# Placement of the mask-fill buffer used to build the neighbourhood-attention bias tables in DRAM

A Trainium2 kernel in Tile, reviewed for correctness before it was run.

## The reference

~~~python
import math
import jax, jax.numpy as jnp
from jax import lax
import numpy as np
D_MODEL = 1024
BATCH = 1
SEQ = 512
DEPTH = 2
GRID_W = 64
CTX_LEN = 256
N_MIXERS = 2
N_HEADS = 16
HEAD_DIM = D_MODEL // N_HEADS
NA_KH = 8
NA_KW = 16
SWA_KV_HEADS = 4
SWA_GROUP = N_HEADS // SWA_KV_HEADS
SWA_WINDOW = 128
SWA_BLOCK = 128
D_FF = 4 * D_MODEL
ROPE_BASE = 10000.0
NORM_EPS = 1e-6
NEG_INF = -1e30
N_NA_LAYERS = (DEPTH + 1) // 2
N_SWA_LAYERS = DEPTH // 2
kernel_name = "hybrid_natten_swa_prefix_dit"
def rms_norm(x, g):
    xf = x.astype(jnp.float32)
    y = xf * lax.rsqrt(jnp.mean(xf * xf, axis=-1, keepdims=True) + NORM_EPS)
    return (y * g.astype(jnp.float32)).astype(x.dtype)
def modulate(h, shift, scale):
    return h * (1 + scale) + shift
def squared_relu_mlp(h, w1, w2):
    return jnp.square(jax.nn.relu(h @ w1)) @ w2
def axial_rope_tables(L):
    t = jnp.arange(L, dtype=jnp.int32)
    row = (t // GRID_W).astype(jnp.float32)
    col = (t % GRID_W).astype(jnp.float32)
    n_freq = HEAD_DIM // 4
    inv = ROPE_BASE ** (-jnp.arange(n_freq, dtype=jnp.float32) / n_freq)
    ang = jnp.stack([row[:, None] * inv, col[:, None] * inv], axis=1)
    return jnp.cos(ang), jnp.sin(ang)
def apply_axial_rope(x, cos, sin):
    B, L, h, dh = x.shape
    xr = x.astype(jnp.float32).reshape(B, L, h, 2, 2, dh // 4)
    x1, x2 = xr[..., 0, :], xr[..., 1, :]
    cb = cos[None, :, None]
    sb = sin[None, :, None]
    out = jnp.stack([x1 * cb - x2 * sb, x1 * sb + x2 * cb], axis=-2)
    return out.reshape(B, L, h, dh).astype(x.dtype)
def context_attention(q, k, v, sink=None):
    B, C, KV, G, dh = q.shape
    s = jnp.einsum('bqkgd,bskd->bkgqs', q, k, preferred_element_type=jnp.float32) * (dh ** -0.5)
    if sink is not None:
        s_sink = jnp.broadcast_to(sink.reshape(1, KV, G, 1, 1).astype(jnp.float32), (B, KV, G, C, 1))
        s = jnp.concatenate([s, s_sink], axis=-1)
    p = jax.nn.softmax(s, axis=-1)[..., :C].astype(v.dtype)
    o = jnp.einsum('bkgqs,bskd->bqkgd', p, v)
    return o.reshape(B, C, KV * G * dh)
def neighborhood_attention(q, k, v, kc, vc, rpb):
    B, L, H, dh = q.shape
    rows = L // GRID_W
    kh = min(NA_KH, rows)
    kw = min(NA_KW, GRID_W)
    n_loc = kh * kw
    scale = dh ** -0.5
    qg = q.reshape(B, rows, GRID_W, H, dh)
    kg = k.reshape(B, rows, GRID_W, H, dh)
    vg = v.reshape(B, rows, GRID_W, H, dh)
    cols = jnp.arange(GRID_W)
    col_start = jnp.clip(cols - kw // 2, 0, GRID_W - kw)
    col_idx = col_start[:, None] + jnp.arange(kw)[None, :]
    col_off = col_idx - cols[:, None] + (NA_KW - 1)
    def one_row(r):
        r0 = jnp.clip(r - kh // 2, 0, rows - kh)
        k_rows = lax.dynamic_slice_in_dim(kg, r0, kh, axis=1)
        v_rows = lax.dynamic_slice_in_dim(vg, r0, kh, axis=1)
        k_win = k_rows[:, :, col_idx]
        v_win = v_rows[:, :, col_idx]
        q_row = lax.dynamic_index_in_dim(qg, r, axis=1, keepdims=False)
        s_loc = jnp.einsum('bqhd,bkqwhd->bhqkw', q_row, k_win,
                           preferred_element_type=jnp.float32) * scale
        row_off = r0 + jnp.arange(kh) - r + (NA_KH - 1)
        bias = rpb[:, row_off[:, None, None], col_off[None, :, :]]
        s_loc = s_loc + jnp.transpose(bias, (0, 2, 1, 3)).astype(jnp.float32)[None]
        s_ctx = jnp.einsum('bqhd,bchd->bhqc', q_row, kc,
                           preferred_element_type=jnp.float32) * scale
        s = jnp.concatenate([s_loc.reshape(B, H, GRID_W, n_loc), s_ctx], axis=-1)
        p = jax.nn.softmax(s, axis=-1).astype(v.dtype)
        p_loc = p[..., :n_loc].reshape(B, H, GRID_W, kh, kw)
        p_ctx = p[..., n_loc:]
        return (jnp.einsum('bhqkw,bkqwhd->bqhd', p_loc, v_win)
                + jnp.einsum('bhqc,bchd->bqhd', p_ctx, vc))
    out = lax.map(one_row, jnp.arange(rows))
    return jnp.transpose(out, (1, 0, 2, 3, 4)).reshape(B, L, H * dh)
def sliding_window_attention(q, k, v, kc, vc, sink):
    B, L, KV, G, dh = q.shape
    C = kc.shape[1]
    T = SWA_BLOCK
    nb = L // T
    scale = dh ** -0.5
    qb = q.reshape(B, nb, T, KV, G, dh)
    pad = jnp.zeros((B, T, KV, dh), k.dtype)
    kp = jnp.concatenate([pad, k, pad], axis=1)
    vp = jnp.concatenate([pad, v, pad], axis=1)
    rel = (jnp.arange(3 * T)[None, :] - T) - jnp.arange(T)[:, None]
    s_sink = jnp.broadcast_to(sink.reshape(1, KV, G, 1, 1).astype(jnp.float32), (B, KV, G, T, 1))
    def one_block(j):
        q_blk = lax.dynamic_index_in_dim(qb, j, axis=1, keepdims=False)
        k_blk = lax.dynamic_slice_in_dim(kp, j * T, 3 * T, axis=1)
        v_blk = lax.dynamic_slice_in_dim(vp, j * T, 3 * T, axis=1)
        kpos = (j - 1) * T + jnp.arange(3 * T)
        valid = (jnp.abs(rel) <= SWA_WINDOW) & ((kpos >= 0) & (kpos < L))[None, :]
        s_loc = jnp.einsum('bqkgd,bskd->bkgqs', q_blk, k_blk,
                           preferred_element_type=jnp.float32) * scale
        s_loc = jnp.where(valid, s_loc, NEG_INF)
        s_ctx = jnp.einsum('bqkgd,bckd->bkgqc', q_blk, kc,
                           preferred_element_type=jnp.float32) * scale
        s = jnp.concatenate([s_loc, s_ctx, s_sink], axis=-1)
        p = jax.nn.softmax(s, axis=-1).astype(v.dtype)
        return (jnp.einsum('bkgqs,bskd->bqkgd', p[..., :3 * T], v_blk)
                + jnp.einsum('bkgqc,bckd->bqkgd', p[..., 3 * T:3 * T + C], vc))
    out = lax.map(one_block, jnp.arange(nb))
    return jnp.transpose(out, (1, 0, 2, 3, 4, 5)).reshape(B, L, KV * G * dh)
def setup_inputs(seed: int = 0) -> dict:
    key = jax.random.key(seed)
    ks = jax.random.split(key, 24)
    f = jnp.float32
    d = D_MODEL
    kv_w = SWA_KV_HEADS * HEAD_DIM
    def nrm(k, shape, scale):
        return jax.random.normal(k, shape, f) * scale
    return {
        "x": nrm(ks[0], (BATCH, SEQ, d), 1.0),
        "c": nrm(ks[1], (BATCH, d), 1.0),
        "ctx": nrm(ks[2], (BATCH, CTX_LEN, d), 1.0),
        "c_ctx": nrm(ks[3], (d,), 1.0),
        "ada_w": nrm(ks[4], (DEPTH, d, 6 * d), 0.5 * d ** -0.5),
        "ada_b": nrm(ks[5], (DEPTH, 6 * d), 0.02),
        "g_mix": 1.0 + nrm(ks[6], (DEPTH, d), 0.02),
        "g_mlp": 1.0 + nrm(ks[7], (DEPTH, d), 0.02),
        "mlp_w1": nrm(ks[8], (DEPTH, d, D_FF), d ** -0.5),
        "mlp_w2": nrm(ks[9], (DEPTH, D_FF, d), D_FF ** -0.5),
        "na_wqkv": nrm(ks[10], (N_NA_LAYERS, d, 3 * d), d ** -0.5),
        "na_q_gain": 1.0 + nrm(ks[11], (N_NA_LAYERS, HEAD_DIM), 0.02),
        "na_k_gain": 1.0 + nrm(ks[12], (N_NA_LAYERS, HEAD_DIM), 0.02),
        "na_rpb": nrm(ks[13], (N_NA_LAYERS, N_HEADS, 2 * NA_KH - 1, 2 * NA_KW - 1), 0.1),
        "na_wo": nrm(ks[14], (N_NA_LAYERS, d, d), d ** -0.5),
        "swa_wqkv": nrm(ks[15], (N_SWA_LAYERS, d, d + 2 * kv_w), d ** -0.5),
        "swa_q_gain": 1.0 + nrm(ks[16], (N_SWA_LAYERS, HEAD_DIM), 0.02),
        "swa_k_gain": 1.0 + nrm(ks[17], (N_SWA_LAYERS, HEAD_DIM), 0.02),
        "swa_sink": nrm(ks[18], (N_SWA_LAYERS, N_HEADS), 0.5),
        "swa_wo": nrm(ks[19], (N_SWA_LAYERS, d, d), d ** -0.5),
    }
def reference(x, c, ctx, c_ctx, ada_w, ada_b, g_mix, g_mlp, mlp_w1, mlp_w2,
              na_wqkv, na_q_gain, na_k_gain, na_rpb, na_wo,
              swa_wqkv, swa_q_gain, swa_k_gain, swa_sink, swa_wo):
    B, L, D = x.shape
    C = ctx.shape[1]
    H, dh, KV, G = N_HEADS, HEAD_DIM, SWA_KV_HEADS, SWA_GROUP
    cos, sin = axial_rope_tables(L)
    silu_c = jax.nn.silu(c)
    silu_cc = jax.nn.silu(c_ctx)
    h_lat = x
    h_ctx = ctx
    for i in range(DEPTH):
        last = i == DEPTH - 1
        j = i // N_MIXERS
        mod_lat = (silu_c @ ada_w[i] + ada_b[i])[:, None, :]
        mod_ctx = (silu_cc @ ada_w[i] + ada_b[i])[None, None, :]
        sh1, sc1, ga1, sh2, sc2, ga2 = jnp.split(mod_lat, 6, axis=-1)
        csh1, csc1, cga1, csh2, csc2, cga2 = jnp.split(mod_ctx, 6, axis=-1)
        u_lat = modulate(rms_norm(h_lat, g_mix[i]), sh1, sc1)
        u_ctx = modulate(rms_norm(h_ctx, g_mix[i]), csh1, csc1)
        if i % N_MIXERS == 0:
            w = na_wqkv[j]
            ql, kl, vl = jnp.split((u_lat @ w).reshape(B, L, 3, H, dh), 3, axis=2)
            qc, kc, vc = jnp.split((u_ctx @ w).reshape(B, C, 3, H, dh), 3, axis=2)
            ql, kl, vl = ql[:, :, 0], kl[:, :, 0], vl[:, :, 0]
            qc, kc, vc = qc[:, :, 0], kc[:, :, 0], vc[:, :, 0]
            ql, qc = rms_norm(ql, na_q_gain[j]), rms_norm(qc, na_q_gain[j])
            kl, kc = rms_norm(kl, na_k_gain[j]), rms_norm(kc, na_k_gain[j])
            y_lat = neighborhood_attention(ql, kl, vl, kc, vc, na_rpb[j]) @ na_wo[j]
            if not last:
                y_ctx = context_attention(qc[:, :, :, None, :], kc, vc) @ na_wo[j]
        else:
            w = swa_wqkv[j]
            pl = u_lat @ w
            pc = u_ctx @ w
            kvw = KV * dh
            ql = pl[..., :D].reshape(B, L, H, dh)
            kl = pl[..., D:D + kvw].reshape(B, L, KV, dh)
            vl = pl[..., D + kvw:].reshape(B, L, KV, dh)
            qc = pc[..., :D].reshape(B, C, H, dh)
            kc = pc[..., D:D + kvw].reshape(B, C, KV, dh)
            vc = pc[..., D + kvw:].reshape(B, C, KV, dh)
            ql, qc = rms_norm(ql, swa_q_gain[j]), rms_norm(qc, swa_q_gain[j])
            kl, kc = rms_norm(kl, swa_k_gain[j]), rms_norm(kc, swa_k_gain[j])
            ql = apply_axial_rope(ql, cos, sin)
            kl = apply_axial_rope(kl, cos, sin)
            y_lat = sliding_window_attention(ql.reshape(B, L, KV, G, dh), kl, vl,
                                             kc, vc, swa_sink[j]) @ swa_wo[j]
            if not last:
                y_ctx = context_attention(qc.reshape(B, C, KV, G, dh), kc, vc,
                                          sink=swa_sink[j]) @ swa_wo[j]
        h_lat = h_lat + ga1 * y_lat
        h_lat = h_lat + ga2 * squared_relu_mlp(
            modulate(rms_norm(h_lat, g_mlp[i]), sh2, sc2), mlp_w1[i], mlp_w2[i])
        if not last:
            h_ctx = h_ctx + cga1 * y_ctx
            h_ctx = h_ctx + cga2 * squared_relu_mlp(
                modulate(rms_norm(h_ctx, g_mlp[i]), csh2, csc2), mlp_w1[i], mlp_w2[i])
    return h_lat
_drawn_inputs = setup_inputs
def setup_inputs(seed=0):
    import zlib
    import numpy as np
    out = dict(_drawn_inputs(seed))
    spreads = {}
    factors = {'g_mix': 8.0,
     'g_mlp': 4.422,
     'na_q_gain': 8.0,
     'na_k_gain': 8.0,
     'na_rpb': 8.0,
     'swa_q_gain': 8.0,
     'swa_k_gain': 8.0,
     'swa_sink': 8.0}
    for name, (base, spread) in spreads.items():
        noise = np.random.default_rng([zlib.crc32(name.encode()), seed]).standard_normal(out[name].shape)
        drawn = base * np.exp(spread * noise) if base else spread * noise
        out[name] = __import__('jax').numpy.asarray(drawn.astype(out[name].dtype))
    for name, factor in factors.items():
        out[name] = (out[name] * factor).astype(out[name].dtype)
    return out
~~~

## The kernel before

This version gave wrong values:

~~~text
output 0 (1, 512, 1024): relative error 4.348e-01 (under 2e-2 is asked for); farthest at (0, 23, 616): -50.19902420043945 for 7.83699893951416
~~~

~~~python
import math
import numpy as np
import concourse.bass as bass
import concourse.tile as tile
from concourse import mybir
F32 = mybir.dt.float32
R32 = mybir.dt.float32r
AF = mybir.ActivationFunctionType
ALU = mybir.AluOpType
AX = mybir.AxisListType
PSUM = bass.MemoryType.PSUM
DRAM = bass.MemoryType.DRAM
D = 1024
L = 512
C = 256
T = L + C
H = 16
DH = 64
FF = 4096
KT = D // 128
GW = 64
GR = L // GW
EPS = 1e-6
NEG = -1e30
class Ring:
    def __init__(self, view, base, size, n):
        self.view, self.base, self.size, self.n, self.i = view, base, size, n, 0
    def next(self, used=None):
        o = self.base + (self.i % self.n) * self.size
        self.i += 1
        return self.view[:, o : o + (used or self.size)]
def build(nc, tc, a):
    from contextlib import ExitStack
    with ExitStack() as es:
        _build(nc, tc, a, es)
def _build(nc, tc, a, es):
    v, s, g, pe, sy = nc.vector, nc.scalar, nc.gpsimd, nc.tensor, nc.sync
    pool = es.enter_context(tc.tile_pool(name="sb", bufs=1))
    psum = es.enter_context(tc.tile_pool(name="ps", bufs=1, space=PSUM))
    dram = es.enter_context(tc.tile_pool(name="dr", bufs=1, space=DRAM))
    def const(name, shape):
        return pool.tile(shape, F32, name=name, tag=name)
    RU, RW, RT, RV, RP = 0, 12288, 21504, 30720, 33792
    RA = pool.tile([128, 36864], R32, name="RA", tag="RA")
    FA = pool.tile([128, 6144 + 8704], F32, name="FA", tag="FA")
    RAf = RA[:].bitcast(F32)
    FX = 6144
    banks = [psum.tile([128, 512], F32, name=f"pq{i}", tag=f"pq{i}")[:] for i in range(8)]
    class Banks:
        def __init__(self, *which):
            self.b, self.i = [banks[w] if isinstance(w, int) else w for w in which], 0
        def next(self):
            self.i += 1
            return self.b[(self.i - 1) % len(self.b)]
    ident = const("ident", [128, 128])
    g.memset(ident[:], 0.0)
    g.affine_select(out=ident[:], in_=ident[:], compare_op=ALU.not_equal, fill=1.0, base=0, pattern=[[-1, 128]], channel_multiplier=1)
    perm = const("perm", [128, 128])
    v.tensor_copy(perm[:, 0:64], ident[:, 64:128])
    v.tensor_copy(perm[:, 64:128], ident[:, 0:64])
    ones = const("ones", [128, 128])
    v.memset(ones[:], 1.0)
    eps = const("eps", [128, 1])
    v.memset(eps[:], EPS)
    s.preload_act_table_set("natural_log_exp_and_others")
    cc = const("cc", [128, KT, 2])
    sy.dma_start(cc[:], a["cc"])
    adab = const("adab", [128, 2, 48])
    gmix = const("gmix", [128, 2, KT])
    gmlp = const("gmlp", [128, 2, KT])
    gq = const("gq", [128, 1])
    gk = const("gk", [128, 1])
    sink = const("sink", [128, H])
    nsink = const("nsink", [128, H])
    g1 = const("g1", [128, 2, DH])
    for dst, src in ((adab, "adab"), (gmix, "gmix"), (gmlp, "gmlp"), (gq, "na_q_gain"), (gk, "na_k_gain")):
        s.dma_start(dst[:], a[src])
    s.dma_start(sink[:], a["sink"].partition_broadcast(128))
    s.dma_start(g1[:, 0, :], a["swa_q_gain"].partition_broadcast(128))
    s.dma_start(g1[:, 1, :], a["swa_k_gain"].partition_broadcast(128))
    v.tensor_scalar(out=gq[:], in0=gq[:], scalar1=DH ** -0.5, scalar2=None, op0=ALU.mult)
    v.tensor_scalar(out=nsink[:], in0=sink[:], scalar1=-1.0, scalar2=None, op0=ALU.mult)
    small_n = [0]
    smalls = pool.tile([128, 24, 4], F32, name="smalls", tag="smalls")
    def small(n=1):
        small_n[0] += 1
        return smalls[:, small_n[0] % 24, 0:n]
    s32 = const("s32", [128, KT, 32])
    v.memset(s32[:], 0.0)
    sg = const("sg", [128, KT, 2])
    s.activation(sg[:], cc[:], AF.Exp, scale=-1.0)
    v.tensor_scalar(out=sg[:], in0=sg[:], scalar1=1.0, scalar2=None, op0=ALU.add)
    v.reciprocal(out=sg[:], in_=sg[:])
    v.tensor_tensor(out=s32[:, :, 0:2], in0=cc[:], in1=sg[:], op=ALU.mult)
    def dump(name, x):
        if "d_" + name in a:
            sy.dma_start(a["d_" + name], x)
    hT_lat = FA[:, 0:4096].rearrange("p (f n) -> p f n", f=KT)
    hT_ctx = FA[:, 4096:6144].rearrange("p (f n) -> p f n", f=KT)
    def u_views(base):
        return (RA[:, base : base + 4096].rearrange("p (f n) -> p f n", f=KT),
                RA[:, base + 4096 : base + 6144].rearrange("p (f n) -> p f n", f=KT))
    uH_lat, uH_ctx = u_views(RU)
    uL_lat, uL_ctx = u_views(RU + 6144)
    def mm(ps, st, mv, start, stop):
        pe.matmul(ps, st, mv, start=start, stop=stop)
    def split(H_, L_, x):
        s.copy(H_, x)
        v.tensor_tensor(out=L_, in0=x, in1=H_.bitcast(F32), op=ALU.subtract)
    mods = [const(f"mods{i}", [128, 6, KT, 2]) for i in range(2)]
    amod = [const(f"amod{i}", [128, 2, KT, 2]) for i in range(2)]
    def ada(layer, kind, ring, ps):
        for k in range(KT):
            w = ring.next(1024)
            sy.dma_start(w, a["ada_w"][layer, k * 128 : (k + 1) * 128, kind * D : (kind + 1) * D])
            for j in range(4):
                pe.matmul(ps[32 * j : 32 * j + 32, 0:256], s32[:, k, :], w[:, 256 * j : 256 * j + 256], start=(k == 0), stop=(k == KT - 1), tile_position=(0, 32 * j))
            if k < KT - 1:
                yield
        row = ring.next(256)
        s.copy(row, ps[:, 0:256])
        for i in range(2):
            pe.transpose(ps[:, 128 * i : 128 * i + 128], row[:, 128 * i : 128 * i + 128], ident[:])
        for i in range(2):
            v.tensor_tensor(
                out=mods[layer][:, kind].rearrange("p (j a) s -> p a j s", a=2)[:, i],
                in0=ps[:, 128 * i : 128 * i + 128].rearrange("p (j s) -> p j s", j=4)[:, :, 0:2],
                in1=adab[:, layer, kind * KT : (kind + 1) * KT].rearrange("p (j a) -> p a j", a=2)[:, i].unsqueeze(2).broadcast_to([128, 4, 2]),
                op=ALU.add)
        if kind in (1, 4):
            gg = (gmix if kind == 1 else gmlp)[:, layer].unsqueeze(2).broadcast_to([128, KT, 2])
            v.scalar_tensor_tensor(out=amod[layer][:, kind // 4], in0=mods[layer][:, kind], scalar=1.0, in1=gg, op0=ALU.add, op1=ALU.mult)
        yield
    def run(gen, n=None):
        while n is None or n > 0:
            if next(gen, "end") == "end":
                return False
            n = None if n is None else n - 1
        return True
    def chain(*gens):
        for x in gens:
            yield from x
    def weave(*gens):
        tot = [n for _, n in gens]
        done = [0] * len(gens)
        while any(d < n for d, n in zip(done, tot)):
            i = min((j for j in range(len(gens)) if done[j] < tot[j]), key=lambda j: ((done[j] + 0.5) / tot[j], j))
            run(gens[i][0], 1)
            done[i] += 1
        for x, _ in gens:
            run(x)
    class Stats:
        def __init__(self, R, n, tmp, ps):
            self.R, self.n, self.tmp, self.ps, self.first = R, n, tmp, ps, True
        def step(self, h):
            if self.first:
                s.activation(self.R, h, AF.Square)
                self.first = False
            else:
                q = self.tmp.next(self.n)
                s.activation(q, h, AF.Square)
                v.tensor_tensor(out=self.R, in0=self.R, in1=q, op=ALU.add)
        def finish(self):
            pe.matmul(self.ps[:, 0 : self.n], ones[:], self.R, start=True, stop=True)
            s.activation(self.R, self.ps[:, 0 : self.n], AF.Ln, bias=eps[:], scale=1.0 / D)
            s.activation(self.R, self.R, AF.Exp, scale=-0.5)
    def modulate(h_of, R, A, sh, uH, uL, tmp, view=None, split_of=None):
        view = view or (lambda x: x)
        for f in range(KT):
            t = tmp(f)
            if split_of is None:
                (g if f % 2 else v).tensor_tensor(out=t, in0=h_of(f), in1=R, op=ALU.mult)
            v.tensor_scalar(out=t, in0=t, scalar1=A[:, f : f + 1], scalar2=sh[:, f : f + 1], op0=ALU.mult, op1=ALU.add)
            s.copy(uH(f), view(t))
            v.tensor_tensor(out=uL(f), in0=view(t), in1=uH(f).bitcast(F32), op=ALU.subtract)
    fr = lambda o, n: FA[:, FX + o : FX + o + n]
    ada_ring = Ring(FA, FX + 3072, 1024, 4)
    ad1, ad0 = ada(0, 1, ada_ring, banks[0]), ada(0, 0, ada_ring, banks[1])
    for f in range(0, KT, 4):
        sy.dma_start(hT_lat[:, f : f + 4], a["xT"][:, f : f + 4])
    run(ad1)
    sy.dma_start(hT_ctx, a["cT"])
    run(ad0)
    Rb = fr(7168, 768)
    sqr = Ring(FA, FX + 7936, 256, 2)
    blocks = [(lambda f, b=b: hT_lat[:, f, b * 256 : b * 256 + 256]) for b in range(2)] + [lambda f: hT_ctx[:, f]]
    uHb = [(lambda f, b=b: uH_lat[:, f, b * 256 : b * 256 + 256]) for b in range(2)] + [lambda f: uH_ctx[:, f]]
    uLb = [(lambda f, b=b: uL_lat[:, f, b * 256 : b * 256 + 256]) for b in range(2)] + [lambda f: uL_ctx[:, f]]
    for b in range(3):
        Rx = Rb[:, b * 256 : b * 256 + 256]
        st = Stats(Rx, 256, sqr, banks[4 + b])
        for f in range(KT):
            st.step(blocks[b](f))
        st.finish()
        for f in range(KT):
            (g if f % 2 else v).tensor_tensor(out=blocks[b](f), in0=blocks[b](f), in1=Rx, op=ALU.mult)
    fill = fr(8448, 256)
    v.memset(fill, NEG)
    bias_d = dram.tile([H, 2, 128, 256], F32, name="bias_d", tag="bias_d")
    rpb = a["rpb"]
    def bias_tables():
        for h in range(0, H, 4):
            hs = slice(h, h + 4)
            for e in range(2):
                sy.dma_start(bias_d[hs, e].rearrange("h p n -> p h n"), fill.unsqueeze(1).broadcast_to([128, 4, 256]))
            yield
        for c in range(16):
            sy.dma_start(bias_d[:, 0, c * 8 : c * 8 + 8, c * 8 : c * 8 + 128], rpb[:, :, 56:184])
            if c % 4 == 3:
                yield
        for c in range(8):
            sy.dma_start(bias_d[:, 1, c * 8 : c * 8 + 8, 128:256], rpb[:, :, (7 - c) * 8 : (7 - c) * 8 + 128])
            sy.dma_start(bias_d[:, 1, 64 + c * 8 : 64 + c * 8 + 8, 0:128], rpb[:, :, (15 - c) * 8 : (15 - c) * 8 + 128])
            if c % 2:
                yield
    raw = Ring(FA, FX, 768, 2)
    xr = Ring(FA, FX + 1536, 256, 2)
    Pr = Ring(FA, FX + 2048, 512, 7)
    otmp = fr(5632, 512)
    biasr = Ring(FA, FX + 6144, 768, 2)
    natr = Ring(FA, FX + 7680, 512, 2)
    w0 = Ring(RA, RW, 1536, 6)
    PTr = Ring(RA, RP, 1024, 3)
    p_qt, p_sc, p_pt, p_pv = Banks(4, 5, 6), Banks(0, 1), Banks(2, 3), Banks(7)
    def tok(uX, t):
        lat, ctx = uX
        return (lambda k: lat[:, k, t * 128 : t * 128 + 128]) if t < 4 else (lambda k: ctx[:, k, (t - 4) * 128 : (t - 4) * 128 + 128])
    def head_norm(x, sq, nh):
        s.activation(sq, x, AF.Square)
        r, y, z = small(nh), small(nh), small(nh)
        v.tensor_reduce(out=r, in_=sq.rearrange("p (h d) -> p h d", h=nh), axis=AX.X, op=ALU.add)
        s.activation(y, r, AF.Ln, bias=eps[:], scale=1.0 / DH)
        g.tensor_scalar(out=z, in0=r, scalar1=1.0 / DH, scalar2=EPS, op0=ALU.mult, op1=ALU.add)
        s.activation(y, y, AF.Exp, scale=-0.5)
        g.tensor_tensor(out=z, in0=z, in1=y, op=ALU.mult)
        g.tensor_tensor(out=z, in0=z, in1=y, op=ALU.mult)
        g.tensor_scalar(out=z, in0=z, scalar1=-0.5, scalar2=1.5, op0=ALU.mult, op1=ALU.add)
        g.tensor_tensor(out=y, in0=y, in1=z, op=ALU.mult)
        return y
    def dup_mult(nat, x, r, nh):
        g.tensor_tensor(out=nat.rearrange("p (h e d) -> p h e d", h=nh, e=2),
                        in0=x.rearrange("p (h d) -> p h d", h=nh).unsqueeze(2).broadcast_to([128, nh, 2, DH]),
                        in1=r.unsqueeze(2).unsqueeze(3).broadcast_to([128, nh, 2, DH]), op=ALU.mult)
    W0 = {}
    def load0(p, units):
        for q in units:
            r = raw.next(768)
            sy.dma_start(r, a["wqkv0"][p, :, q * 768 : (q + 1) * 768])
            u = w0.next()
            split(u[:, 0:768], u[:, 768:1536], r)
            for i in range(2):
                W0[p, 2 * q + i] = (u[:, i * 384 : (i + 1) * 384], u[:, 768 + i * 384 : 768 + (i + 1) * 384])
    def views0(p):
        Tb = RT + (p % 2) * 4608
        T = [RA[:, Tb + i * 1536 : Tb + (i + 1) * 1536].rearrange("p (h n) -> p h n", h=2) for i in range(3)]
        Vb = RV + (p % 2) * 1536
        return T + [RA[:, Vb : Vb + 1536].rearrange("p (t h d) -> p t h d", t=6, h=2)]
    def qkv0(p):
        T1, T2, KK, V = views0(p)
        for t in range(6):
            ps = p_qt.next()[:, 0:384]
            sH, sL = tok((uH_lat, uH_ctx), t), tok((uL_lat, uL_ctx), t)
            for k in range(KT):
                mm(ps, sH(k), W0[p, k][0], k == 0, False)
                mm(ps, sH(k), W0[p, k][1], False, False)
                mm(ps, sL(k), W0[p, k][0], False, k == KT - 1)
            x = xr.next()
            s.copy(x, ps[:, 0:256])
            pv3 = ps[:, 256:384].rearrange("p (h d) -> p h d", h=2)
            s.copy(V[:, t, :, 0:64], pv3)
            v.tensor_tensor(out=V[:, t, :, 64:128], in0=pv3, in1=V[:, t, :, 0:64].bitcast(F32), op=ALU.subtract)
            nat = natr.next()
            r = head_norm(x, nat[:, 0:256], 4)
            dup_mult(nat, x, r, 4)
            pt = p_qt.next()
            for i in range(4):
                pe.transpose(pt[:, i * 128 : i * 128 + 128], nat[:, i * 128 : i * 128 + 128], ident[:])
            pq = pt[:, 0:256].rearrange("p (h n) -> p h n", h=2)
            pk = pt[:, 256:512].rearrange("p (h n) -> p h n", h=2)
            if t < 3:
                parts = [(0, 128, 64 + t * 128)]
            elif t == 3:
                parts = [(0, 64, 448), (64, 128, 0)]
            else:
                parts = [(0, 128, t * 128)]
            for lo, hi, at in parts:
                n = hi - lo
                s.activation(T1[:, :, at : at + n], pq[:, :, lo:hi], AF.Copy, scale=gq[:])
                v.scalar_tensor_tensor(out=T2[:, :, at : at + n], in0=pq[:, :, lo:hi], scalar=gq[:], in1=T1[:, :, at : at + n].bitcast(F32), op0=ALU.mult, op1=ALU.subtract)
            at = t * 128
            s.activation(KK[:, :, at : at + 128], pk, AF.Copy, scale=gk[:])
            v.scalar_tensor_tensor(out=KK[64:128, :, at : at + 128], in0=pk[64:128], scalar=gk[64:128], in1=KK[64:128, :, at : at + 128].bitcast(F32), op0=ALU.mult, op1=ALU.subtract)
            if p < 7 and t == 2:
                load0(p + 1, (0, 1))
            if p < 7 and t == 5:
                load0(p + 1, (2, 3))
            yield
    OT_lat, OT_ctx = hT_lat, hT_ctx
    def scores(ps, T1, T2, q0, K):
        mm(ps, T1[:, q0 : q0 + 128], K, True, False)
        mm(ps, T2[:, q0 : q0 + 128], K, False, True)
    def evac_pt(ps, lo, hi):
        pt = PTr.next()
        n = hi - lo
        h_, l_ = pt[:, 0:n], pt[:, 512 : 512 + n]
        s.copy(h_, ps[:, lo:hi])
        v.tensor_tensor(out=l_, in0=ps[:, lo:hi], in1=h_.bitcast(F32), op=ALU.subtract)
        return h_, l_
    def merge(out, ps, i):
        n = ps.shape[1]
        m = slice(64 * i, 64 * i + 64)
        o = slice(64 - 64 * i, 128 - 64 * i)
        s.copy(otmp[m, 0:n], ps[o])
        v.tensor_tensor(out=out[m], in0=ps[m], in1=otmp[m, 0:n], op=ALU.add)
    def attn0(p, i):
        h = 2 * p + i
        T1, T2, KK, V = views0(p)
        T1, T2, K = T1[:, i], T2[:, i], KK[:, i]
        b = biasr.next()
        sy.dma_start(b[:, 0:256], bias_d[h, 0])
        sy.dma_start(b[:, 512:768], bias_d[h, 1])
        if h < 2:
            v.memset(b[:, 256:512], 0.0)
        Kc = K[:, 512:768]
        Ps = []
        for t in range(4):
            ps = p_sc.next()
            if t == 0:
                scores(ps[:, 0:256], T1, T2, 0, Kc)
                Ke = K[:, 0:512].rearrange("p (s n) -> p s n", s=4)[:, 0:4:3]
                scores(ps[:, 256:512], T1, T2, 0, Ke)
                bb = b[:, 256:768]
            else:
                scores(ps[:, 0:256], T1, T2, t * 128, K[:, (t - 1) * 128 : (t + 1) * 128])
                scores(ps[:, 256:512], T1, T2, t * 128, Kc)
                bb = b[:, 0:512]
            P = Pr.next()
            nm, sm = small(), small()
            v.tensor_tensor_reduce(out=P, in0=ps, in1=bb, scale=-1.0, scalar=1e38, op0=ALU.add, op1=ALU.min, accum_out=nm)
            s.activation(P, P, AF.Exp, bias=nm, scale=-1.0, accum_out=sm)
            v.reciprocal(out=sm, in_=sm)
            v.tensor_scalar(out=P, in0=P, scalar1=sm, scalar2=None, op0=ALU.mult)
            Ps.append(P)
            if t % 2:
                yield
        ps = p_sc.next()
        Pc = Pr.next()
        for t in range(2):
            scores(ps[:, t * 256 : t * 256 + 256], T1, T2, 512 + t * 128, Kc)
        nm, sm = small(2), small(2)
        v.tensor_reduce(out=nm, in_=ps.rearrange("p (t n) -> p t n", t=2), axis=AX.X, op=ALU.max, negate=True)
        for t in range(2):
            s.activation(Pc[:, t * 256 : t * 256 + 256], ps[:, t * 256 : t * 256 + 256], AF.Exp, bias=nm[:, t : t + 1], accum_out=sm[:, t : t + 1])
        v.reciprocal(out=sm, in_=sm)
        for t in range(2):
            v.tensor_scalar(out=Pc[:, t * 256 : t * 256 + 256], in0=Pc[:, t * 256 : t * 256 + 256], scalar1=sm[:, t : t + 1], scalar2=None, op0=ALU.mult)
        yield
        po = p_pv.next()
        W_, A_, B_, C_ = Ps
        def tr(ps, at, P, c0, idt=ident):
            pe.transpose(ps[:, at : at + 128], P[:, c0 : c0 + 128], idt[:])
        Vs = lambda t: V[:, t, i]
        n_pv = [0]
        def pv(out, t, hl):
            for x in hl:
                mm(out, Vs(t), x, n_pv[0] == 0, n_pv[0] == 11)
                n_pv[0] += 1
        for c in range(2):
            ps = p_pt.next()
            pe.transpose(ps.rearrange("p (s n) -> p s n", s=8)[:, 0:8:7], W_[:, c * 128 : c * 128 + 128], perm[:])
            for j, P in enumerate((A_, B_, C_)):
                tr(ps, 64 + j * 128, P, 256 + c * 128)
            pv(po[:, 0:512], 4 + c, evac_pt(ps, 0, 512))
        yield
        ps = p_pt.next()
        tr(ps, 0, W_, 256)
        tr(ps, 128, A_, 0)
        tr(ps, 256, A_, 128)
        tr(ps, 384, B_, 0)
        hl = evac_pt(ps, 64, 512)
        pv(po[:, 0:192], 0, [x[:, 0:192] for x in hl])
        pv(po[:, 64:320], 1, [x[:, 192:448] for x in hl])
        yield
        ps = p_pt.next()
        tr(ps, 0, B_, 128)
        tr(ps, 128, C_, 0)
        tr(ps, 256, C_, 128)
        tr(ps, 384, W_, 384)
        hl = evac_pt(ps, 0, 448)
        pv(po[:, 192:448], 2, [x[:, 0:256] for x in hl])
        pv(po[:, 320:512], 3, [x[:, 256:448] for x in hl])
        merge(OT_lat[:, p], po, i)
        yield
        ps = p_pt.next()
        for c in range(2):
            for t in range(2):
                tr(ps, c * 256 + t * 128, Pc, t * 256 + c * 128)
        hl = evac_pt(ps, 0, 512)
        po = p_pv.next()[:, 0:256]
        for c in range(2):
            for e in range(2):
                mm(po, Vs(4 + c), hl[e][:, c * 256 : c * 256 + 256], c + e == 0, c + e == 2)
        merge(OT_ctx[:, p], po, i)
        yield
    OH_lat, OH_ctx, OL_lat, OL_ctx = uH_lat, uH_ctx, uL_lat, uL_ctx
    def split_o(p, ctx=True):
        split(OH_lat[:, p], OL_lat[:, p], OT_lat[:, p])
        if ctx:
            split(OH_ctx[:, p], OL_ctx[:, p], OT_ctx[:, p])
    load0(0, (0, 1, 2, 3))
    for b in range(3):
        modulate(blocks[b], None, amod[0][:, 0, :, b // 2], mods[0][:, 0, :, b // 2], uHb[b], uLb[b], blocks[b], split_of=True)
    weave((chain(ada(0, 2, ada_ring, banks[0]), ada(0, 3, ada_ring, banks[1])), 16), (qkv0(0), 6), (bias_tables(), 12))
    dump("ul0H", uH_lat.bitcast(F32))
    dump("uc0H", uH_ctx.bitcast(F32))
    fh_ring = Ring(FA, 2048, 1024, 2)
    for p in range(8):
        at = (chain(attn0(p, 0), attn0(p, 1)), 14)
        if p == 0:
            p_qt = Banks(4, 5)
            weave(at, (qkv0(1), 6), (chain(ada(0, 4, fh_ring, banks[6]), ada(0, 5, fh_ring, banks[6])), 16))
            p_qt = Banks(4, 5, 6)
        elif p < 7:
            weave(at, (qkv0(p + 1), 6))
        else:
            weave(at)
    dump("ol0", OT_lat)
    dump("oc0", OT_ctx)
    for p in range(8):
        split_o(p)
    wu = Ring(RA, RW, 2048, 9)
    def load_wo(name, half, raw):
        W = []
        for q in range(4):
            r = raw.next()
            sy.dma_start(r, a[name][half, q])
            u = wu.next()
            split(u[:, 0:1024], u[:, 1024:2048], r)
            W += [(u[:, i * 512 : i * 512 + 512], u[:, 1024 + i * 512 : 1024 + i * 512 + 512]) for i in range(2)]
        return W
    def wo(W0, name, raw, layer, T_ctx, bk, view, st_lat, st_ctx):
        for f in range(KT):
            sy.dma_start(hT_lat[:, f], (a["xT"] if layer == 0 else h_d)[:, f])
            if T_ctx:
                sy.dma_start(hT_ctx[:, f], a["cT"][:, f])
        for half in range(2):
            W = W0 if half == 0 else load_wo(name, 1, raw)
            def gemm(ps, j, OH, OL):
                sl = slice(j * 128, j * 128 + 128)
                for k in range(KT):
                    mm(ps, W[k][0][:, sl], OH[:, k], k == 0, False)
                    mm(ps, W[k][0][:, sl], OL[:, k], False, False)
                    mm(ps, W[k][1][:, sl], OH[:, k], False, k == KT - 1)
            for j in range(4):
                f = half * 4 + j
                ps = bk.next()
                gemm(ps, j, OH_lat, OL_lat)
                v.scalar_tensor_tensor(out=view(hT_lat[:, f]), in0=view.psum(ps), scalar=mods[layer][:, 2, f, 0:1], in1=view(hT_lat[:, f]), op0=ALU.mult, op1=ALU.add)
                st_lat.step(hT_lat[:, f])
            if half:
                st_lat.finish()
            if T_ctx:
                for j in range(4):
                    f = half * 4 + j
                    ps = bk.next()[:, 0:256]
                    gemm(ps, j, OH_ctx, OL_ctx)
                    v.scalar_tensor_tensor(out=hT_ctx[:, f], in0=ps, scalar=mods[layer][:, 2, f, 1:2], in1=hT_ctx[:, f], op0=ALU.mult, op1=ALU.add)
                    st_ctx.step(hT_ctx[:, f])
                if half:
                    st_ctx.finish()
    def mlp(layer, T_ctx, raw, tmp, side, st_lat, st_ctx):
        if T_ctx:
            p1, p1c, p2, p2c = Banks(4, 5), Banks(0, 1), Banks(2, 3), Banks(6)
        else:
            p1, p1c, p2, p2c = Banks(4, 5, 0, 1), Banks(0), Banks(2, 3, 6, 7), None
        nt = T if T_ctx else L
        hr = Ring(RA, RV, 1536, 4)
        w1, w2 = a["w1"][layer], a["w2"][layer]
        def load(src):
            r = raw.next()
            sy.dma_start(r, src)
            u = wu.next()
            split(u[:, 0:1024], u[:, 1024:2048], r)
            return u[:, 0:1024], u[:, 1024:2048]
        def relu2(ps, n, hH, hL):
            r = tmp.next(n)
            s.activation(r, ps, AF.Relu)
            q = tmp.next(n)
            v.scalar_tensor_tensor(out=q, in0=ps, scalar=0.0, in1=r, op0=ALU.max, op1=ALU.mult)
            s.copy(hH, q)
            v.tensor_tensor(out=hL, in0=q, in1=hH.bitcast(F32), op=ALU.subtract)
        def mlp1(c):
            out = []
            for j in range(2):
                wH, wL = load(w1[2 * c + j])
                u = hr.next()
                hH, hL = u[:, 0:nt], u[:, 768 : 768 + nt]
                ps = p1.next()
                pc = p1c.next()[:, 0:256] if T_ctx else None
                for k in range(KT):
                    sl = slice(k * 128, k * 128 + 128)
                    st, sp = k == 0, k == KT - 1
                    mm(ps, wH[:, sl], uH_lat[:, k], st, False)
                    if T_ctx:
                        mm(pc, wH[:, sl], uH_ctx[:, k], st, False)
                    mm(ps, wH[:, sl], uL_lat[:, k], False, False)
                    if T_ctx:
                        mm(pc, wH[:, sl], uL_ctx[:, k], False, False)
                    mm(ps, wL[:, sl], uH_lat[:, k], False, sp)
                    if T_ctx:
                        mm(pc, wL[:, sl], uH_ctx[:, k], False, sp)
                relu2(ps, 512, hH[:, 0:512], hL[:, 0:512])
                if T_ctx:
                    relu2(pc, 256, hH[:, 512:768], hL[:, 512:768])
                out.append((hH, hL))
            return out
        def mlp2(c, hs, last):
            W = [load(w2[2 * c + j]) for j in range(2)]
            def one(ps, f, lo, hi, hT, col):
                sl = slice(f * 128, f * 128 + 128)
                for j in range(2):
                    wH, wL = W[j]
                    hH, hL = hs[j]
                    mm(ps, wH[:, sl], hH[:, lo:hi], j == 0, False)
                    mm(ps, wH[:, sl], hL[:, lo:hi], False, False)
                    mm(ps, wL[:, sl], hH[:, lo:hi], False, j == 1)
                v.scalar_tensor_tensor(out=hT[:, f], in0=ps, scalar=mods[layer][:, 5, f, col : col + 1], in1=hT[:, f], op0=ALU.mult, op1=ALU.add)
            if last:
                for f in range(KT):
                    one(p2.next(), f, 0, 512, hT_lat, 0)
                    if T_ctx:
                        st_lat.step(hT_lat[:, f])
                    else:
                        sy.dma_start(a["out"][:, f], hT_lat[:, f])
                if T_ctx:
                    st_lat.finish()
                    for f in range(KT):
                        one(p2c.next()[:, 0:256], f, 512, 768, hT_ctx, 1)
                        st_ctx.step(hT_ctx[:, f])
                    st_ctx.finish()
            else:
                for f in range(KT):
                    one(p2.next(), f, 0, 512, hT_lat, 0)
                    if T_ctx:
                        one(p2c.next()[:, 0:256], f, 512, 768, hT_ctx, 1)
        NCH = FF // 256
        nxt = mlp1(0)
        for c in range(NCH):
            now = nxt
            if c + 1 < NCH:
                nxt = mlp1(c + 1)
            run(side, 3)
            mlp2(c, now, c == NCH - 1)
        run(side)
    def same(x):
        return x
    same.psum = lambda x: x
    def rows(x):
        return x.rearrange("p (c r) -> p r c", r=GR)
    rows.psum = lambda x: x.rearrange("p (r c) -> p r c", r=GR)
    raw2 = Ring(FA, FX, 1024, 3)
    adar = Ring(FA, FX + 3072, 1024, 2)
    tmp = Ring(FA, FX + 5120, 512, 5)
    Rm = fr(7680, 768)
    R_lat, R_ctx = Rm[:, 0:512], Rm[:, 512:768]
    new_stats = lambda: (Stats(R_lat, 512, tmp, banks[2]), Stats(R_ctx, 256, tmp, banks[3]))
    st = new_stats()
    wo(load_wo("wo0", 0, Ring(FA, FX, 1024, 2)), "wo0", raw2, 0, True, Banks(4, 5, 6, 0, 1, 7), same, *st)
    dump("hl0a", hT_lat)
    dump("hc0a", hT_ctx)
    def norm2(layer, T_ctx):
        modulate(lambda f: hT_lat[:, f], R_lat, amod[layer][:, 1, :, 0], mods[layer][:, 3, :, 0], lambda f: uH_lat[:, f], lambda f: uL_lat[:, f], lambda f: tmp.next())
        if T_ctx:
            modulate(lambda f: hT_ctx[:, f], R_ctx, amod[layer][:, 1, :, 1], mods[layer][:, 3, :, 1], lambda f: uH_ctx[:, f], lambda f: uL_ctx[:, f], lambda f: tmp.next(256))
    norm2(0, True)
    st = new_stats()
    mlp(0, True, raw2, tmp, chain(*(ada(1, kind, adar, banks[7]) for kind in (1, 0, 2, 4, 3, 5))), *st)
    dump("hl0b", hT_lat)
    dump("hc0b", hT_ctx)
    h_d = dram.tile([128, KT, L], F32, name="h_d", tag="h_d")
    byrow = lambda x: x.rearrange("p (r c) -> p r c", r=GR)
    modulate(lambda f: hT_lat[:, f], R_lat, amod[1][:, 0, :, 0], mods[1][:, 0, :, 0], lambda f: byrow(uH_lat[:, f]), lambda f: byrow(uL_lat[:, f]), lambda f: tmp.next(), view=rows)
    for f in range(KT):
        sy.dma_start(h_d[:, f], hT_lat[:, f])
    modulate(lambda f: hT_ctx[:, f], R_ctx, amod[1][:, 0, :, 1], mods[1][:, 0, :, 1], lambda f: uH_ctx[:, f], lambda f: uL_ctx[:, f], lambda f: tmp.next(256))
    dump("ul1H", uH_lat.bitcast(F32))
    dump("uc1H", uH_ctx.bitcast(F32))
    raw = Ring(FA, FX, 1024, 2)
    xr = Ring(FA, FX + 2048, 512, 2)
    Pr = Ring(FA, FX + 3072, 640, 6)
    natr = Ring(FA, FX + 6912, 512, 2)
    otmp = fr(7936, 512)
    mask = FA[:, 4096:4992]
    rope = FA[:, 4992:6016].rearrange("p (e t d) -> p e t d", e=4, t=4)
    wkv = Ring(RA, RW, 2048, 4)
    wq = Ring(RA, RW, 2048, 3)
    PTr = Ring(RA, RP, 1024, 3)
    V1 = RA[:, RV : RV + 3072].rearrange("p (t h d) -> p t h d", t=6, h=4)
    K1b = RW + 6144 + 8192
    K1 = RA[:, K1b : K1b + 3072].rearrange("p (h n) -> p h n", h=4)
    p_mm, p_pt, p_pv, p_sc = Banks(4, 5), Banks(3, 6), Banks(7), Banks(0, 1)
    g.memset(mask, 0.0)
    g.affine_select(out=mask[:, 256:384], in_=mask[:, 256:384], compare_op=ALU.is_ge, fill=NEG, base=0, pattern=[[1, 128]], channel_multiplier=-1)
    g.affine_select(out=mask[:, 512:640], in_=mask[:, 512:640], compare_op=ALU.is_ge, fill=NEG, base=0, pattern=[[-1, 128]], channel_multiplier=1)
    sy.dma_start(rope[:, 0:2], a["rope"])
    gsw = const("gsw", [128, 2, DH])
    v.tensor_copy(gsw[:].rearrange("p e (x y j) -> p e x y j", x=2, y=2)[:, :, :, 0], g1[:].rearrange("p e (x y j) -> p e x y j", x=2, y=2)[:, :, :, 1])
    v.tensor_copy(gsw[:].rearrange("p e (x y j) -> p e x y j", x=2, y=2)[:, :, :, 1], g1[:].rearrange("p e (x y j) -> p e x y j", x=2, y=2)[:, :, :, 0])
    for e, gg in ((0, g1), (1, gsw)):
        v.tensor_tensor(out=rope[:, 2 + e], in0=rope[:, e], in1=gg[:, 1].unsqueeze(1).broadcast_to([128, 4, DH]), op=ALU.mult)
        v.scalar_tensor_tensor(out=rope[:, e], in0=rope[:, e], scalar=DH ** -0.5, in1=gg[:, 0].unsqueeze(1).broadcast_to([128, 4, DH]), op0=ALU.mult, op1=ALU.mult)
    def roped(ps, t, e):
        xy = xr.next()
        x, y = xy[:, 0:256], xy[:, 256:512]
        nat = natr.next()
        z = nat[:, 256:512]
        s.copy(x, ps)
        r = head_norm(x, nat[:, 0:256], 4)
        h4 = lambda w: w.rearrange("p (h d) -> p h d", h=4)
        if t is None:
            g.tensor_tensor(out=h4(y), in0=h4(x), in1=g1[:, 1].unsqueeze(1).broadcast_to([128, 4, DH]), op=ALU.mult)
        else:
            g.tensor_tensor(out=h4(y), in0=h4(x), in1=rope[:, 2 * e, t].unsqueeze(1).broadcast_to([128, 4, DH]), op=ALU.mult)
            h5 = lambda w: w.rearrange("p (h x y j) -> p h x y j", h=4, x=2, y=2)
            sn = rope[:, 2 * e + 1, t].rearrange("p (x y j) -> p x y j", x=2, y=2)
            for half in range(2):
                g.tensor_tensor(out=h5(z)[:, :, :, half], in0=h5(x)[:, :, :, 1 - half], in1=sn[:, :, half].unsqueeze(1).broadcast_to([128, 4, 2, 16]), op=ALU.mult)
            g.tensor_tensor(out=y, in0=y, in1=z, op=ALU.add)
        dup_mult(nat, y, r, 4)
        return nat
    def kv1():
        W = []
        for q in range(4):
            r = raw.next()
            sy.dma_start(r, a["wkv1"][q])
            u = wkv.next()
            split(u[:, 0:1024], u[:, 1024:2048], r)
            W += [(u[:, i * 512 : i * 512 + 512], u[:, 1024 + i * 512 : 1024 + i * 512 + 512]) for i in range(2)]
        for t in range(6):
            ps = p_mm.next()
            sH, sL = tok((uH_lat, uH_ctx), t), tok((uL_lat, uL_ctx), t)
            for k in range(KT):
                mm(ps, sH(k), W[k][0], k == 0, False)
                mm(ps, sH(k), W[k][1], False, False)
                mm(ps, sL(k), W[k][0], False, k == KT - 1)
            pv4 = ps[:, 256:512].rearrange("p (h d) -> p h d", h=4)
            s.copy(V1[:, t, :, 0:64], pv4)
            v.tensor_tensor(out=V1[:, t, :, 64:128], in0=pv4, in1=V1[:, t, :, 0:64].bitcast(F32), op=ALU.subtract)
            nat = roped(ps[:, 0:256], t if t < 4 else None, 1)
            pt = p_mm.next()
            for i in range(4):
                pe.transpose(pt[:, i * 128 : i * 128 + 128], nat[:, i * 128 : i * 128 + 128], ident[:])
            pk = pt.rearrange("p (h n) -> p h n", h=4)
            kd = K1[:, :, t * 128 : t * 128 + 128]
            s.copy(kd, pk)
            v.tensor_tensor(out=kd[64:128], in0=pk[64:128], in1=kd[64:128].bitcast(F32), op=ALU.subtract)
    W1 = {}
    def load1(gr):
        for q in range(2):
            r = raw.next()
            sy.dma_start(r, a["wq1"][gr, q])
            u = wq.next()
            split(u[:, 0:1024], u[:, 1024:2048], r)
            for i in range(4):
                W1[gr, q * 4 + i] = (u[:, i * 256 : i * 256 + 256], u[:, 1024 + i * 256 : 1024 + i * 256 + 256])
    def views1(gr):
        Tb = RW + 6144 + (gr % 2) * 4096
        return [RA[:, Tb + i * 2048 : Tb + (i + 1) * 2048].rearrange("p (h n) -> p h n", h=4) for i in range(2)]
    def q1(gr):
        T1, T2 = views1(gr)
        for t in range(4):
            ps = p_mm.next()[:, 0:256]
            sH, sL = tok((uH_lat, uH_ctx), t), tok((uL_lat, uL_ctx), t)
            for k in range(KT):
                W = W1[gr, k]
                mm(ps, sH(k), W[0], k == 0, False)
                mm(ps, sH(k), W[1], False, False)
                mm(ps, sL(k), W[0], False, k == KT - 1)
            nat = roped(ps, t, 0)
            pt = p_mm.next()
            for i in range(4):
                pe.transpose(pt[:, i * 128 : i * 128 + 128], nat[:, i * 128 : i * 128 + 128], ident[:])
            pq = pt.rearrange("p (h n) -> p h n", h=4)
            at = slice(t * 128, t * 128 + 128)
            s.copy(T1[:, :, at], pq)
            v.tensor_tensor(out=T2[:, :, at], in0=pq, in1=T1[:, :, at].bitcast(F32), op=ALU.subtract)
            if t == 3 and gr < 3:
                load1(gr + 1)
            yield
    def attn1(gr, j):
        T1, T2 = views1(gr)
        h = gr * 4 + j
        T1, T2, K = T1[:, j], T2[:, j], K1[:, gr]
        Kc = K[:, 512:768]
        Ps = [None] * 4
        col = {}
        for t in (1, 0, 2, 3):
            q0 = t * 128
            ps = p_sc.next()
            nk = 640 if t in (1, 2) else 512
            if t in (1, 2):
                scores(ps[:, 0:256], T1, T2, q0, Kc)
                scores(ps[:, 256:512], T1, T2, q0, K[:, q0 - 128 : q0 + 128])
                px = banks[2][:, 128 * (t - 1) : 128 * t]
                scores(px, T1, T2, q0, K[:, q0 + 128 : q0 + 256])
                mk = mask[:, 0:512]
                col[t] = {t - 1: 256, t: 384, t + 1: 512, 4: 0, 5: 128}
            elif t == 0:
                scores(ps[:, 0:256], T1, T2, q0, K[:, 0:256])
                scores(ps[:, 256:512], T1, T2, q0, Kc)
                mk = mask[:, 384:896]
                col[t] = {0: 0, 1: 128, 4: 256, 5: 384}
            else:
                scores(ps[:, 0:256], T1, T2, q0, Kc)
                scores(ps[:, 256:512], T1, T2, q0, K[:, 256:512])
                mk = mask[:, 0:512]
                col[t] = {4: 0, 5: 128, 2: 256, 3: 384}
            P = Pr.next(nk)
            nm, sm, es_ = small(), small(), small()
            v.tensor_tensor_reduce(out=P[:, 0:512], in0=ps, in1=mk, scale=-1.0, scalar=nsink[:, h : h + 1], op0=ALU.add, op1=ALU.min, accum_out=nm)
            if nk == 640:
                n1, nm = nm, small()
                v.tensor_tensor_reduce(out=P[:, 512:640], in0=px, in1=mask[:, 512:640], scale=-1.0, scalar=n1, op0=ALU.add, op1=ALU.min, accum_out=nm)
            s.activation(P, P, AF.Exp, bias=nm, scale=-1.0, accum_out=sm)
            s.activation(es_, sink[:, h : h + 1], AF.Exp, bias=nm)
            v.tensor_tensor(out=sm, in0=sm, in1=es_, op=ALU.add)
            v.reciprocal(out=sm, in_=sm)
            v.tensor_scalar(out=P, in0=P, scalar1=sm, scalar2=None, op0=ALU.mult)
            Ps[t] = P
            if t in (0, 3):
                yield
        po = p_pv.next()
        n_pv = [0]
        def pv(out, b, hl):
            for x in hl:
                mm(out, V1[:, b, gr], x, n_pv[0] == 0, n_pv[0] == 11)
                n_pv[0] += 1
        def trs(ps, at, b, ts):
            for t in ts:
                c0 = col[t][b]
                pe.transpose(ps[:, at : at + 128], Ps[t][:, c0 : c0 + 128], ident[:])
                at += 128
        for c in range(2):
            ps = p_pt.next()
            trs(ps, 0, 4 + c, range(4))
            pv(po, 4 + c, evac_pt(ps, 0, 512))
        yield
        ps = p_pt.next()
        trs(ps, 0, 0, (0, 1))
        trs(ps, 256, 3, (2, 3))
        hl = evac_pt(ps, 0, 512)
        pv(po[:, 0:256], 0, [x[:, 0:256] for x in hl])
        pv(po[:, 256:512], 3, [x[:, 256:512] for x in hl])
        yield
        for b in (1, 2):
            ps = p_pt.next()
            trs(ps, 0, b, (b - 1, b, b + 1))
            pv(po[:, (b - 1) * 128 : (b + 2) * 128], b, evac_pt(ps, 0, 384))
        merge(OT_lat[:, h // 2], po, h % 2)
        yield
    kv1()
    load1(0)
    run(q1(0))
    for gr in range(4):
        at = (chain(*(attn1(gr, j) for j in range(4))), 20)
        if gr < 3:
            weave(at, (q1(gr + 1), 4))
        else:
            weave(at)
    dump("ol1", OT_lat)
    for p in range(8):
        split_o(p, ctx=False)
    raw2 = Ring(FA, FX, 1024, 5)
    tmp = Ring(FA, FX + 5120, 512, 5)
    wu = Ring(RA, RW, 2048, 9)
    st = new_stats()
    wo(load_wo("wo1", 0, raw), "wo1", raw2, 1, False, Banks(4, 5, 0, 1, 7, 6), rows, *st)
    dump("hl1a", hT_lat)
    norm2(1, False)
    mlp(1, False, raw2, tmp, iter(()), None, None)
def layout(inputs):
    f = lambda n: np.asarray(inputs[n])
    con = np.ascontiguousarray
    def feat(x):
        return con(x.T.reshape(KT, 128, -1).transpose(1, 0, 2))
    o = {}
    x = f("x")[0].reshape(GR, GW, D).transpose(1, 0, 2).reshape(L, D)
    o["xT"] = feat(x)
    o["cT"] = feat(f("ctx")[0])
    o["cc"] = feat(np.stack([f("c")[0], f("c_ctx")]))
    o["ada_w"] = con(f("ada_w"))
    o["adab"] = con(f("ada_b").reshape(2, 48, 128).transpose(2, 0, 1))
    o["gmix"] = con(f("g_mix").reshape(2, KT, 128).transpose(2, 0, 1))
    o["gmlp"] = con(f("g_mlp").reshape(2, KT, 128).transpose(2, 0, 1))
    for n in ("na_q_gain", "na_k_gain"):
        o[n] = con(np.concatenate([f(n)[0]] * 2).reshape(128, 1))
    for n in ("swa_q_gain", "swa_k_gain"):
        o[n] = con(f(n)[0])
    o["sink"] = con(f("swa_sink")[0])
    r = f("na_rpb")[0].transpose(0, 2, 1)
    o["rpb"] = con(np.stack([r[:, :, 7 - i : 15 - i] for i in range(GR)], 1).reshape(H, GR, 248))
    w = f("na_wqkv")[0].reshape(KT, 128, 3, 8, 128)
    o["wqkv0"] = con(w.transpose(3, 1, 0, 2, 4).reshape(8, 128, KT * 384))
    for n, m in (("na_wo", "wo0"), ("swa_wo", "wo1")):
        o[m] = con(f(n)[0].reshape(4, 2, 128, 2, 512).transpose(3, 0, 2, 1, 4).reshape(2, 4, 128, 1024))
    w = f("swa_wqkv")[0]
    o["wkv1"] = con(w[:, D:].reshape(4, 2, 128, 512).transpose(0, 2, 1, 3).reshape(4, 128, 1024))
    o["wq1"] = con(w[:, :D].reshape(2, 4, 128, 4, 256).transpose(3, 0, 2, 1, 4).reshape(4, 2, 128, 1024))
    o["w1"] = con(f("mlp_w1").reshape(2, KT, 128, 32, 128).transpose(0, 3, 2, 1, 4).reshape(2, 32, 128, 1024))
    o["w2"] = con(f("mlp_w2").reshape(2, 32, 128, 1024))
    inv = 10000.0 ** (-np.arange(16, dtype=np.float32) / np.float32(16))
    t = np.arange(L)
    ang = np.stack([(t // GW).astype(np.float32)[:, None] * inv, (t % GW).astype(np.float32)[:, None] * inv], 1).astype(np.float32)
    cs, sn = np.cos(ang), np.sin(ang)
    tab = np.stack([np.stack([cs, cs], 2), np.stack([-sn, sn], 2)]).astype(np.float32).reshape(2, 4, 128, DH)
    o["rope"] = con(tab.transpose(2, 0, 1, 3))
    return o
def unlayout(out):
    y = np.asarray(out).transpose(2, 1, 0).reshape(GW, GR, D).transpose(1, 0, 2)
    return np.ascontiguousarray(y.reshape(1, L, D))
def kernel(**inputs):
    import concourse.bacc as bacc
    from concourse.bass_utils import run_bass_kernel_spmd
    nc = bacc.Bacc("TRN2", target_bir_lowering=False, num_devices=1)
    arrays, aps = {}, {}
    for name, x in layout(inputs).items():
        arrays[f"in_{name}_dram"] = x
        aps[name] = nc.dram_tensor(f"in_{name}_dram", x.shape, mybir.dt.from_np(x.dtype), kind="ExternalInput").ap()
    aps["out"] = nc.dram_tensor("out_0_dram", (128, KT, L), F32, kind="ExternalOutput").ap()
    with tile.TileContext(nc) as tc:
        build(nc, tc, aps)
    r = run_bass_kernel_spmd(nc, [arrays], core_ids=[0])
    return unlayout(r.results[0]["out_0_dram"])
~~~

## The change

The kernel builds per-head bias tables in DRAM by first flooding them with -1e30 from a small SBUF buffer and then writing the relative-position entries over the allowed windows. The change gives that buffer a new home in the shared scratch tile `FA`, at the start of the range that later serves the probability ring. The table construction can then be interleaved with the first QKV projection and the adaLN projections, and the ring takes the space over once attention begins.

~~~diff
--- before.py
+++ after.py
@@ -193,9 +193,9 @@
             st.step(blocks[b](f))
         st.finish()
         for f in range(KT):
             (g if f % 2 else v).tensor_tensor(out=blocks[b](f), in0=blocks[b](f), in1=Rx, op=ALU.mult)
-    fill = fr(8448, 256)
+    fill = fr(2048, 256)
     v.memset(fill, NEG)
     bias_d = dram.tile([H, 2, 128, 256], F32, name="bias_d", tag="bias_d")
     rpb = a["rpb"]
     def bias_tables():
~~~

## The check

The check is the build for the chip, then a run in the instruction-level simulator with its race detector on. The run must end, and the outputs must be finite and agree with the reference within bounds. The ways it can end:

A. it passes
B. a data race: two accesses to the same memory (SBUF, PSUM or DRAM) that nothing orders, a PSUM bank conflict among them
C. a semaphore race: a wait that different increments can meet, or an increment or clear that is not ordered with a wait and can change what the wait sees
D. deadlock or hang: instructions wait on each other for ever, whether the build finds the cycle, the simulator stops, or the run times out
E. NaN or inf turns up in an output or on the way
F. wrong values: finite, but they differ from the reference by more than the check allows
G. a read of memory that was never written or still holds another tile's data, or an access out of bounds
H. the build refuses the kernel: no space, an operand or instruction that the hardware rules do not allow, or a check of the builder such as low-precision accumulation
I. the chip stops the program with an error

## The review, before the run

**The moved buffer.** Offsets below are relative to `FX`. During the first `weave` the live ranges are:
- `raw` 0..1536
- `xr` 1536..2048
- `ada_ring` 3072..7168
- `natr` 7680..8704

The old `fill` at 8448..8704 was the second half of `natr` slot 1. The weave keys are (done+0.5)/total. The four flooding steps run at 0.042, 0.125, 0.208 and 0.292, and `qkv0` runs t=0 at 0.083 and t=1 at 0.25. `dup_mult` at t=1 therefore overwrote `fill` before the flood of heads 12..15. Those heads received ordinary numbers instead of `NEG`, which explains the earlier finite error without a race.

The new `fill` is 2048..2304. No range listed above touches it. It lies in `Pr` slot 0 (2048..2560), first written in `attn0(0, 0)`, which is traced after the weave. All 12 steps of `bias_tables` (4+4+4 yields) are finished by then. Tile orders the first `P` write behind the DMA reads of the same bytes. `fh_ring` is `Ring(FA, 2048, ...)` without `FX`, so it sits in `hT_lat` columns 2048..4096, not here.

**Bias contents.** Tokens are column-major (c*8+r). For rotated tiles 1..3 the column offset is 7+w, so `rpb[:, :, 56:184]` is right. For tile 0, columns 56..63 use `(7 - c) * 8` and columns 0..7 use `(15 - c) * 8`, ending at 248. `b[:, 256:512]` is zeroed once in each of the two `biasr` slots and never overwritten by later loads.

**Masked softmax.** `P` becomes 1e30, the min starts from 1e38, and `exp(-P + nm)` gives 0. Every row has valid keys, so no sum is zero.

**PV in layer 0.** The matmul count is 4+2+2+2+2 = 12, matching `n_pv[0] == 11`. The first matmul covers all 512 columns with start set. Slices 64..512 and 0..448 map to the correct query columns. `perm` sends tile 0 to columns 0..63 and 448..511.

**Rings in `RA`.**
- `w0`: six slots; the load at t=5 reuses slots whose matmuls are already issued.
- `views0` alternates on p%2, and its `T1`, `T2` and `KK` views end exactly at `RV`.
- `wu` ends at 30720, and `hr` holds two chunks of two.
- In layer 1, `wq` and `T1` overlay `wkv` only after `kv1`.

**Scratch in layer 1.** `Pr` ends at 6912, `natr` at 7936 and `otmp` at 8448. `mask` and `rope` sit in `hT_ctx`, written after its last reader.

**SWA.** The mask slices match the key order for each t. The `col` maps agree with `trs`. The sink enters both the minimum and the sum. The RoPE gain swap `gsw` is correct.

**Side generators.** Each `ada` yields 8 times. Six of them give 48, matching 16 trips of `run(side, 3)`. The `attn0` count is 14 and the `attn1` count is 20.

**PSUM.** Concurrent users are on separate banks. In the first attention weave `p_qt` drops to 4 and 5 while `ada` uses bank 6. Score halves in one bank are sequential groups, so clearing written-bits in the second does not harm the first; the Trainium skill's "PSUM — Partial Sum Buffer" page says a start clears bits, not data.

**Layouts.** `h_d` is saved before `OT_lat` overwrites `hT_lat`. The `rows` view converts back to column-major in the second `wo`, and `unlayout` reverses the host order.

**Numerics.** Gains of 8 make the softmax very sharp. Scores carry high and low parts of both operands, the projections keep three of the four split products, and `head_norm` has a Newton step.

**Build.** The change adds no allocation, shape or instruction. The previous version built and ran to finite values.

**Least trust.** The first `weave` over shared `FA` scratch deserves it, since only hand-written offsets keep the buffers apart there. A second value error hidden behind the old one is the remaining risk, though tracing both layers found none.

Chances: A 0.89, B 0.02, C 0.01, D 0.01, E 0.01, F 0.04, G 0.01, H 0.005, I 0.005

Forecast: A

## The result

The version passed the check.

## Why

The decisive evidence is the pair of versions. The earlier one gave a relative error of 4.348e-01. This one differs only in `fill = fr(2048, 256)` and passes, so the old place of that buffer was the cause of the failure.

**Old place.** `natr = Ring(FA, FX + 7680, 512, 2)` has slots at 7680..8192 and 8192..8704 past `FX`. The old `fill`, 8448..8704, was the upper half of slot 1.

`weave` steps the generator with the smallest `(done[j] + 0.5) / tot[j]`. `bias_tables` floods four heads per step, at 0.042, 0.125, 0.208 and 0.292. `qkv0(0)` runs t=0 at 0.083 and t=1 at 0.25.

The second tile takes slot 1, and `dup_mult` writes all 512 of its columns. The fourth flood, heads 12..15, therefore copied normalised key values instead of `NEG`, so out-of-window keys of those heads kept weight. Tile orders that DMA after the write. The result is wrong values with nothing unordered for a race detector to find.

**New place.** 2048..2304 lies in a gap during the first weave:
- `raw` ends at 1536.
- `xr` ends at exactly 2048.
- `ada_ring` starts at 3072.
- `natr` starts at 7680.

The earlier statistics scratch (`Rb`, `sqr`) covers 7168..8448, also clear of it.

The later owner is slot 0 of `Pr = Ring(FA, FX + 2048, 512, 7)`, first written in `attn0(0, 0)`. That code comes after the weave, whose last loop, `for x, _ in gens: run(x)`, drains each generator. All flooding DMAs are then already in Tile's access history, so the `Pr` write waits for their reads. Weaving `bias_tables` with `attn0` could let `Pr` overwrite `fill` before a flood copies it, and `attn0` would also read `bias_d` before it is complete. Placing `fill` at 1792 would collide with `xr`.

**Flood, then table entries.** The `rpb` DMAs rewrite bytes of `bias_d` that the flood wrote. The Trainium skill's page "DMA: Bandwidth & Descriptors" says that sharing a queue does not order two such DMAs. `bias_d` is a Tile tile, so Tile puts the wait in. The windows fit: the last `e = 0` block ends at column 120 + 128 = 248, and the tile-0 source ends at 15·8 + 128 = 248.

**Other shared scratch.** `fh_ring = Ring(FA, 2048, 1024, 2)` has no `FX`, so it covers `hT_lat` for f = 4..7. Besides that ring, the weave that uses it writes only `OT_lat[:, 0]` within `hT_lat`, and the modulation that read those columns is traced earlier. In the layer-0 MLP stage the scratch abuts exactly: `raw2` 0..3072, `adar` to 5120, `tmp` to 7680, `Rm` to 8448.

**Accumulation.** Each latent PV group issues twelve matmuls, matching `n_pv[0] == 11`, and its first covers all 512 columns. Those columns are the whole bank, whose written-bits the start clears, so no later matmul of the group meets an old bit.

**Not settled.** The passing error is not printed, so the margin under 2e-2 is unknown. No intermediate was dumped, so the damage to heads 12..15 comes from the count above. A run with `fill` kept at 8448 and the flood moved ahead of `qkv0(0)` was not run.

## On a chip

The sharp softmaxes and the norm in `Stats.finish`, which has no Newton step, rest on the chip's spline `Exp` and `Ln`: the skill page "ScalarE: Activation LUTs" gives `exp` a measured error of up to 165 ULP on trn2. How the chip rounds the float32r products behind the high/low splits is shown by nothing here.

## The review in hindsight

The forecast was right. The step that decided it was working out the weave keys: "The four flooding steps run at 0.042, 0.125, 0.208 and 0.292, and `qkv0` runs t=0 at 0.083 and t=1 at 0.25." This explained the earlier finite error and showed why only heads 12..15 were hit. Listing the live ranges then showed that the new range is free until `Pr` takes it after the weave.

One line holds but was given without its argument for one case: "Concurrent users are on separate banks." In the layer-0 MLP, `new_stats` uses `banks[2]` and `banks[3]`, which `p2 = Banks(2, 3)` also uses. That is safe because `st_lat.finish()` and `st_ctx.finish()` come after the latent `one(p2.next(), ...)` calls of the last chunk, and Tile orders accesses to one bank. The review did not say so. It also left the MLP scratch map unlisted.

## What to carry to other kernels

When a buffer is placed by hand inside a larger tile, list the ranges of everything live between its first write and its last read, including generators that a weave interleaves. Count the interleaving order, because a ring may reach the overlapping slot only on its second trip. Automatic ordering makes an overlap deterministic without making it correct: the earlier version finished with finite wrong values.
